# A change to a kernel

A Trainium2 kernel in Tile. Each change is traced through the code before it is run; then its result is given, and at the end why.

## The inputs

From the reference program:

~~~python
D_MODEL = 1024
BATCH = 1
SEQ = 1024
DEPTH = 1
DEC_BATCH = 8
DEC_SEQ = 1
PAST_LEN = 2048
PAGE_SIZE = 128
RW_HEADS = 8
RW_HEAD_DIM = 64
RW_WIDTH = RW_HEADS * RW_HEAD_DIM
DECAY_LORA = 64
ICLR_LORA = 64
GATE_LORA = 128
RW_COLS = 3 * RW_WIDTH + DECAY_LORA + ICLR_LORA + GATE_LORA
GN_EPS = 64e-5
MLA_HEADS = 8
QK_NOPE = 64
QK_ROPE = 32
V_HEAD = 64
Q_LORA = 384
KV_LORA = 256
MLA_COLS = Q_LORA + KV_LORA + QK_ROPE
ROPE_THETA = 10000.0
Q_BLOCK = 128
ATTN_SCALE = (QK_NOPE + QK_ROPE) ** -0.5
IN_COLS = RW_COLS + MLA_COLS + 2 * D_MODEL
N_EXPERTS = 64
TOP_K = 8
N_GROUPS = 8
TOPK_GROUPS = 4
EXPERT_FF = 256
SHARED_FF = 256
ROUTED_SCALE = 2.5
MOE_BLOCK = 128
DN_ALPHA = (2 * DEPTH) ** 0.25
DN_BETA = (8 * DEPTH) ** -0.25
LN_EPS = 1e-5
RMS_EPS = 1e-6
kernel_name = 'hybrid_rwkv7_mla_moe_decode_step'
~~~

The reference program's inputs, by name, type and shape:

~~~text
x_prompt: float32 [1, 1024, 1024]
x_sample: float32 [8, 1, 1024]
c_prompt: float32 [1, 1024]
c_sample: float32 [8, 1024]
cache_ckv: float32 [1, 160, 128, 256]
cache_krope: float32 [1, 160, 128, 32]
state_wkv: float32 [1, 8, 8, 64, 64]
state_shift: float32 [1, 8, 1792]
page_table: int32 [8, 16]
w_ada: float32 [1, 1024, 6144]
b_ada: float32 [1, 6144]
w_in: float32 [1, 1024, 4512]
mu_shift: float32 [1, 1792]
w_decay0: float32 [1, 512]
w_decay_up: float32 [1, 64, 512]
a0: float32 [1, 512]
w_iclr_up: float32 [1, 64, 512]
w_gate_up: float32 [1, 128, 512]
k_k: float32 [1, 512]
k_a: float32 [1, 512]
r_k: float32 [1, 512]
lnx_g: float32 [1, 512]
lnx_b: float32 [1, 512]
w_branch_a: float32 [1, 512, 1024]
g_qnorm: float32 [1, 384]
w_uq: float32 [1, 384, 768]
g_kvnorm: float32 [1, 256]
w_uk: float32 [1, 256, 512]
w_uv: float32 [1, 256, 512]
w_branch_b: float32 [1, 512, 1024]
w_out: float32 [1, 1024, 1024]
ln1_g: float32 [1, 1024]
ln1_b: float32 [1, 1024]
w_router: float32 [1, 1024, 64]
b_router: float32 [1, 64]
w_exp_gate: float32 [1, 64, 1024, 256]
w_exp_up: float32 [1, 64, 1024, 256]
w_exp_down: float32 [1, 64, 256, 1024]
w_sh_gate: float32 [1, 1024, 256]
w_sh_up: float32 [1, 1024, 256]
w_sh_down: float32 [1, 256, 1024]
ln2_g: float32 [1, 1024]
ln2_b: float32 [1, 1024]
~~~

## The kernel

This version passes the check below. Parts that the changes do not touch are left out, as marked.

~~~python
import math
from contextlib import ExitStack, nullcontext
import numpy as np
import concourse.bass as bass
import concourse.tile as tile
from concourse import mybir
F32 = mybir.dt.float32
F32R = mybir.dt.float32r
BF = mybir.dt.bfloat16
I32 = mybir.dt.int32
U32 = mybir.dt.uint32
AF = mybir.ActivationFunctionType
OP = mybir.AluOpType
AX = mybir.AxisListType
PSUM = bass.MemoryType.PSUM
DRAM = bass.MemoryType.DRAM
NT = 1032
# ... lines 18 to 24 left out
def layout_constants():
# ... lines 26 to 32 left out
    parts['eye64'] = (s == t)
# ... lines 34 to 59 left out
    early = ('ident', 'gmask', 'eye64', 'blk', 'sel8', 'sel8T', 'ones')
# ... lines 61 to 76 left out
STRIDE = 1160
# ... lines 78 to 100 left out
class Kern:
    def __init__(self, ctx, tc, I, O, dbg=None):
        self.ctx, self.tc, self.nc, self.I, self.O = ctx, tc, tc.nc, I, O
        self.dbg = dbg or (lambda *a: None)
        self.ident_n = 0
    def pool(self, name, bufs=1, space=None):
# ... lines 107 to 109 left out
    def c(self, name):
        late, o, w = COFF[name]
        return self.CN[late][:, o:o + w]
# ... lines 113 to 119 left out
    def banks(self, ctx, **n):
        self.bk = {k: ctx.enter_context(self.tc.tile_pool(name='ps' + k, bufs=v, space=PSUM, reuse_waits='tile'))
                   for k, v in n.items()}
    def ps(self, name, use='mm'):
        return self.bk[use].tile([128, 512], F32, tag=use, name=name)
    def tr(self, out, in_, n=None):
        k = in_.shape[0]
        b = in_.base_partition() if hasattr(in_, 'base_partition') else 0
        self.nc.tensor.transpose(out, in_, self.ident[b:b + k, b:b + k])
    def setup(self):
        nc = self.nc
        self.cc = self.ctx.enter_context(ExitStack())
        self.cp = self.cc.enter_context(self.tc.tile_pool(name='const', bufs=1, reuse_waits='tile'))
# ... lines 133 to 140 left out
    def vecs(self, pool):
        nc, I = self.nc, self.I
        rows = pool.tile([48, 128], F32, name='vrows')
        self.voff = {}
        o = 0
        for nm, n in (('mu_shift', 14), ('w_decay0', 4), ('a0', 4), ('k_k', 4), ('k_a', 4), ('r_k', 4),
                      ('lnx_g', 4), ('lnx_b', 4), ('g_qnorm', 3), ('g_kvnorm', 2)):
            nc.gpsimd.dma_start(rows[o:o + n, :], I[nm].rearrange("o (m p) -> (o m) p", p=128))
# ... lines 149 to 151 left out
        ps = self.ps('psv')
        self.tr(ps[:, 0:o], rows[:o, :])
        nc.vector.tensor_copy(self.VT[:, :o], ps[:, 0:o])
        self.omka = self.cp.tile([128, 4], F32, name='omka')
        nc.vector.tensor_scalar(self.omka, self.v('k_a', 0, 4), -1.0, 1.0, op0=OP.mult, op1=OP.add)
        self.nkkk = self.cp.tile([128, 4], F32, name='nkkk')
        nc.vector.tensor_scalar(self.nkkk, self.v('k_k', 0, 4), -1.0, None, op0=OP.mult)
        self.gL = self.cp.tile([128, 4, 16], F32, name='gL')
# ... lines 160 to 162 left out
    def ada_head(self, pool):
        nc, I = self.nc, self.I
# ... lines 165 to 170 left out
        ps = self.ps('psc').rearrange("p (k t) -> p k t", t=64)
        for k in range(8):
            self.tr(ps[:, k, :9], sg[:, k * 128:(k + 1) * 128])
# ... lines 174 to 178 left out
        nc, I = self.nc, self.I
# ... lines 180 to 186 left out
    def ada_bias(self, g, pool):
        nc = self.nc
        self.badd = pool.tile([128, 512], F32, tag='badd', name='badd', bufs=1)
        for q in range(4):
            o = g * 2048 + q * 512
            nc.gpsimd.dma_start(self.badd[32 * q:32 * q + 32, :], self.I['b_ada'][0:1, o:o + 512].to_broadcast([32, 512]))
        for q in range(4):
            if (g * 4 + q) // 2 in (1, 4):
                s = self.badd[32 * q:32 * q + 32, :]
                nc.gpsimd.tensor_scalar(s, s, 1.0, None, op0=OP.add)
    def ada_rows(self, g, pool):
        nc = self.nc
        nc.vector.tensor_add(self.badd, self.badd, self.pada)
        if g == 0:
            ps = self.ps('psmt')
            for j in range(4):
                self.tr(ps[:, j * 128:(j + 1) * 128], self.badd[:, j * 128:(j + 1) * 128])
# ... lines 204 to 210 left out
    def load_x(self, t, pool):
        nc, I = self.nc, self.I
# ... lines 213 to 221 left out
        for k in range(8):
            ps = self.ps(f'psx{t}{k}')
            for j in range(4):
                self.tr(ps[:, j * 128:(j + 1) * 128], self.xr[t - 3 + j][:, k * 128:(k + 1) * 128])
            if k % 2:
                nc.scalar.activation(xT[:, k], ps, AF.Copy)
            else:
                nc.vector.tensor_copy(xT[:, k], ps)
    def make_h(self, pool):
        nc, I = self.nc, self.I
        self.hh = self.hpool.tile([128, 8, NT], F32R, name='hh')
# ... lines 233 to 238 left out
        for k in range(8):
            self.tr(psx[:, k, :8], xs[:, k * 128:(k + 1) * 128])
        for half in range(2):
            for k in range(8):
                x = self.xT[half][:, k]
                cs = slice(half * 512, half * 512 + 512)
                nc.scalar.activation(self.hh[:, k, cs], x, AF.Identity, bias=sh(k), scale=sc(k))
                if k % 2:
                    nc.gpsimd.tensor_scalar(x, x, sc(k), sh(k), op0=OP.mult, op1=OP.add)
                else:
                    nc.vector.tensor_scalar(x, x, sc(k), sh(k), op0=OP.mult, op1=OP.add)
# ... lines 250 to 255 left out
    def win(self, cols, name, p, act=None):
        nc, I, pool = self.nc, self.I, self.wp
# ... lines 258 to 265 left out
        nc.scalar.activation(hi[:, :, :o], raw[:, :, :o], AF.Copy)
        nc.vector.tensor_sub(lo[:, :, :o], raw[:, :, :o], hi[:, :, :o].bitcast(F32))
        for c0, n in CH:
# ... lines 269 to 272 left out
            nc.scalar.activation(p[:o, c0:c0 + n], ps[:o, :n], act or AF.Copy)
# ... lines 274 to 285 left out
    def mix(self, p, i, pool, out=None):
# ... lines 287 to 292 left out
        if out is None:
            nc.vector.scalar_tensor_tensor(p, d, self.v('mu_shift', i), p, op0=OP.mult, op1=OP.add)
        else:
            o1, o2 = out
            nc.vector.scalar_tensor_tensor(o1, d[:, :NP].rearrange("p (c t) -> p c t", t=64), self.v('mu_shift', i),
                                           p[:, :NP].rearrange("p (c t) -> p c t", t=64), op0=OP.mult, op1=OP.add)
            nc.vector.scalar_tensor_tensor(o2, d[:, NP:], self.v('mu_shift', i), p[:, NP:], op0=OP.mult, op1=OP.add)
    def shift_state(self, pool):
        nc, I = self.nc, self.I
        ss = pool.tile([8, 1792], F32, tag='ss', name='ss', bufs=1)
        nc.scalar.dma_start(ss, I['state_shift'][0])
        ps = self.ps('psss').rearrange("p (k t) -> p k t", t=32)
        for k in range(14):
            self.tr(ps[:, k, :8], ss[:, k * 128:(k + 1) * 128])
# ... lines 307 to 309 left out
    def shift_out(self, pool):
        nc = self.nc
        so = pool.tile([9, 1792], F32, tag='ss', name='so', bufs=1)
        for g in range(4):
            n = min(4, 14 - g * 4)
            ps = self.ps(f'psso{g}')
            for j in range(n):
                self.tr(ps[:9, j * 128:(j + 1) * 128], self.plast[:, g * 4 + j, :])
            nc.scalar.activation(so[:, g * 512:g * 512 + n * 128], ps[:9, :n * 128], AF.Copy)
        nc.scalar.dma_start(self.O['shift_prompt'][0], so[0:1, :])
        nc.scalar.dma_start(self.O['shift_sample'][0], so[1:9, :])
    def stage_b(self, pool):
        nc, I = self.nc, self.I
# ... lines 323 to 341 left out
        for i in range(4):
# ... lines 343 to 345 left out
            sq = pool.tile([128, NT], F32, tag='tmp', name=f'sq{i}', bufs=6)
            nc.scalar.activation(sq, p, AF.Square, scale=self.v('k_k', i))
            sqs.append(sq)
        nin = pool.tile([8, NT], F32, tag='nin', name='nin', bufs=1)
        for c0, n in CH:
# ... lines 351 to 354 left out
            nc.vector.tensor_scalar(nin[:, c0:c0 + n], ps[0:8, :n], 1e-12, None, op0=OP.add)
# ... lines 356 to 366 left out
        for i in range(4):
# ... lines 368 to 370 left out
            avr = pool.tile([128, 16, 3, 64], F32, tag='avr', name=f'avr{i}', bufs=1)
            bk = pool.tile([128, 16, 2, 64], F32, tag='bk', name=f'bk{i}', bufs=1)
            sv = lambda j: self.sv[:, j, i, :]
            self.mix(vv, 8 + i, pool, out=(avr[:, :, 2, :], sv(5)))
# ... lines 375 to 385 left out
            nc.vector.tensor_tensor_scan(s1[:, :NP], rmask, s1[:, :NP], 0.0, op0=OP.mult, op1=OP.add)
# ... lines 387 to 390 left out
            nc.vector.tensor_copy(self.gL[:, i, :], ga[:, :, 64])
# ... lines 392 to 398 left out
            nc.vector.tensor_scalar(km, a, self.v('k_a', i), self.omka[:, i:i + 1], op0=OP.mult, op1=OP.add)
# ... lines 400 to 403 left out
            nc.vector.tensor_mul(avr[:, :, 1, :], c3(nkk[:, :NP]), ga[:, :, 0:64])
            nc.vector.tensor_mul(avr[:, :, 0, :], c3(r[:, :NP]), ga[:, :, 1:65])
# ... lines 406 to 411 left out
            for c0, n in CH:
                ps = self.ps('psb')
                nc.tensor.matmul(ps[:, :n], self.Lrk[:, i, :], r[:, c0:c0 + n], start=True, stop=True)
                nc.scalar.activation(bv[:, c0:c0 + n], ps[:, :n], AF.Copy)
            nc.vector.tensor_mul(c3(bv[:, :NP]), c3(bv[:, :NP]), avr[:, :, 2, :])
            nc.vector.tensor_mul(bv[:, NP:], bv[:, NP:], sv(5))
            nc.gpsimd.tensor_scalar(bv, bv, self.v('lnx_b', i), None, op0=OP.add)
            for t, d, odd in ((avr, self.avrD[i], (0, 2, 1)), (bk, self.bkD[i], (1, 0))):
# ... lines 420 to 423 left out
    def mla_in(self, pool, keep):
# ... lines 425 to 431 left out
        for tl, nm in ((q, 'g_qnorm'), (kv, 'g_kvnorm')):
# ... lines 433 to 435 left out
            for t in tl:
                sq = pool.tile([128, NT], F32, tag='sq', name='sqm', bufs=3)
                nc.scalar.activation(sq, t, AF.Square)
                sqs.append(sq)
            for c0, n in CH:
                ps = self.ps('psq')
                for j, sq in enumerate(sqs):
                    nc.tensor.matmul(ps[:, :n], self.c('ones'), sq[:, c0:c0 + n], start=(j == 0), stop=(j == len(tl) - 1))
# ... lines 444 to 448 left out
    def rw_load(self, i, pool):
        nc = self.nc
        avr = pool.tile([128, 16, 3, 64], F32, tag='avr2', name=f'avr2{i}', bufs=1)
        bk = pool.tile([128, 16, 2, 64], F32, tag='bk2', name=f'bk2{i}', bufs=1)
        for t, src in ((avr, self.avrD), (bk, self.bkD)):
            nc.sync.dma_start(t.rearrange("p (h c) a k -> p h (c a k)", h=4),
                              src[:, :, i * 4:i * 4 + 4].rearrange("h p c a k -> p h (c a k)"))
        return avr, bk
    def rw_gram(self, i, avr, bk, pool):
        nc = self.nc
        GB = pool.tile([128, 16, 2, 3, 64], F32, tag='G', name=f'G{i}', bufs=2)
        for p in range(4):
            ps = [self.ps(f'psg{hh}') for hh in range(2)]
            for j in range(8):
                c, hh = j // 2, j % 2
                r, x = slice(hh * 64, hh * 64 + 64), p * 4 + c
# ... lines 465 to 471 stand in the diff
        for b in range(2):
            for hh in range(2):
                o = hh * 64 + b * 32
                nc.sync.dma_start(self.ND[i][b].rearrange("(x h) s t -> h s x t", h=2)[hh],
                                  GB[o:o + 32, :, hh, 2, b * 32:b * 32 + 32])
        return GB
    def rw_trans(self, i, avr, bk, GB, pool):
        nc = self.nc
        AX = pool.tile([128, 16, 3, 64], F32, tag='AX', name=f'AX{i}', bufs=2)
        for p in range(4):
            x = slice(p * 4, p * 4 + 4)
            ps = self.ps('pst')
            for c in range(4):
                self.tr(ps[:, c * 128:(c + 1) * 128], avr[:, p * 4 + c, 1:3, :].rearrange("p a t -> p (a t)"))
            p4 = ps.rearrange("p (c h k) -> p c h k", c=4, h=2)
            nc.vector.tensor_copy(AX[0:64, x, 1:3, :], p4[0:64])
            nc.scalar.activation(AX[64:128, x, 0:2, :], p4[64:128], AF.Copy)
# ... lines 489 to 495 stand in the diff
        nt = pool.tile([128, 2048], F32, tag='solve', name=f'solve{i}', bufs=1)
        N = nt[:, 0:1024].rearrange("p (s t) -> p s t", t=32)
        Tf = nt[:, 1024:1536]
        T = Tf.rearrange("p (s t) -> p s t", t=32)
        tmp = nt[:, 1536:2048]
        for par in range(2):
            nc.sync.dma_start(nt[par * 64:par * 64 + 64, 0:1024], self.ND[i].rearrange("b n s t -> (b n) (s t)"))
        nc.gpsimd.memset(Tf, 0.0)
        for par in range(2):
            nc.gpsimd.memset(Tf[par * 64:par * 64 + 64, par:512:34], 1.0)
        for s in range(31):
            n, m = 31 - s, s // 2 + 1
            t3 = tmp[:, :m * n].rearrange("p (j t) -> p j t", t=n)
            nc.vector.tensor_tensor(t3, T[:, 0:m, s:s + 1].to_broadcast([128, m, n]),
                                    N[:, s, None, s + 1:].to_broadcast([128, m, n]), op=OP.mult)
            nc.vector.tensor_add(T[:, 0:m, s + 1:], T[:, 0:m, s + 1:], t3)
        nc.scalar.activation(tmp.rearrange("p (t s) -> p t s", s=16), T.rearrange("p s t -> p t s"), AF.Copy)
# ... lines 513 to 515 left out
    def rw_merge(self, i, GB, pool):
# ... lines 517 to 519 left out
        for hh in range(2):
# ... lines 521 to 526 left out
        ps = [self.ps('psy') for hh in range(2)]
        for x in range(16):
            for hh in range(2):
                o = hh * 64
                nc.tensor.matmul(ps[hh][o + 32:o + 64, x * 32:x * 32 + 32], GB[o:o + 32, x, hh, 2, 32:64], PY[o:o + 32, x, :],
                                 start=True, stop=True)
        for hh in range(2):
            o = hh * 64
            nc.scalar.activation(PY[o + 32:o + 64].rearrange("p x (s r) -> p x r s", r=2),
                                 ps[hh][o + 32:o + 64, :].rearrange("p (x r s) -> p x r s", r=2, s=16), AF.Copy)
        ps = [self.ps('psp') for hh in range(2)]
# ... lines 538 to 542 left out
        for hh in range(2):
            o = hh * 64
            nc.scalar.activation(T[o:o + 32, :, 32:64], ps[hh][o:o + 32, :].rearrange("p (a b) -> p a b", b=32), AF.Copy)
        return T
    def rw_x(self, i, GB, AX):
        nc = self.nc
        for g in range(2):
            for hh in range(2):
                ps = self.ps('psX')
                o, q = hh * 64, 64 - hh * 64
                for j in range(8):
                    x = g * 8 + j
                    nc.tensor.matmul(ps[o:o + 64, j * 64:(j + 1) * 64], GB[q:q + 64, x, hh, 2, :], AX[q:q + 64, x, 2 * hh, :],
                                     start=True, stop=True)
                nc.scalar.activation(AX[o:o + 64, g * 8:g * 8 + 8, 2 * hh, :], ps[o:o + 64, :].rearrange("p (x k) -> p x k", x=8),
# ... lines 558 to 565 stand in the diff
        for p in range(4):
            xs = slice(p * 4, p * 4 + 4)
            ps = [self.ps('psw') for hh in range(2)]
            for c in range(4):
                for hh in range(2):
                    r = slice(hh * 64, hh * 64 + 64)
                    nc.tensor.matmul(ps[hh][r, c * 128:(c + 1) * 128], T[r, p * 4 + c, :],
                                     AX[r, p * 4 + c, hh:hh + 2, :].rearrange("p a b -> p (a b)"), start=True, stop=True)
            for hh in range(2):
                r = slice(hh * 64, hh * 64 + 64)
                nc.scalar.activation(AX[r, xs, hh:hh + 2, :], ps[hh][r].rearrange("p (x a b) -> p x a b", x=4, a=2), AF.Copy)
            ps = [self.ps('psm') for hh in range(2)]
            for c in range(4):
                for hh in range(2):
                    r = slice(hh * 64, hh * 64 + 64)
                    nc.tensor.matmul(ps[hh][r, c * 128:(c + 1) * 128], AX[r, p * 4 + c, 1, :],
                                     GB[r, p * 4 + c, hh, 0:2, :].rearrange("p a b -> p (a b)"), start=True, stop=True)
            for hh in range(2):
                r = slice(hh * 64, hh * 64 + 64)
                m = MQ[r, xs].rearrange("p x a k -> p (x a k)")
                nc.vector.tensor_add(m, m, ps[hh][r])
# ... lines 587 to 631 stand in the diff
        for p in range(4):
            self.tr(ps[0:64, p * 128:(p + 1) * 128], St[:, p, 0, :])
        wk = pool.tile([128, 2, 512], F32, tag='OT', name='wk', bufs=1)[0:64, 0].rearrange("p (b c) -> p b c", c=64)
        nc.scalar.activation(wk.rearrange("p a b -> p (a b)"), ps[0:64, :], AF.Copy)
        nc.sync.dma_start(self.O['wkv_prompt'][0, 0].rearrange("h v k -> v h k"), wk)
    def rwkv(self, pool):
        F = lambda nm, shape: self.dr.tile(shape, F32, name=nm)
        self.ND = [F(f'ND{i}', [2, 32, 32, 32]) for i in range(4)]
        self.TD = [F(f'TD{i}', [2, 32, 32, 32]) for i in range(4)]
        self.PD = [F(f'PD{i}', [32, 32, 2, 16]) for i in range(4)]
        G, AX, MQ = {}, {}, {}
        def front(i):
            avr, bk = self.rw_load(i, pool)
            G[i] = self.rw_gram(i, avr, bk, pool)
            AX[i] = self.rw_trans(i, avr, bk, G[i], pool)
            MQ[i] = self.rw_mq(i, avr, pool)
            self.rw_x(i, G[i], AX[i])
            self.rw_solve(i, pool)
        def back(i):
            T = self.rw_merge(i, G[i], pool)
            self.rw_wu(i, G[i], AX[i], T, MQ[i], pool)
        St = pool.tile([128, 4, 4, 64], F32, tag='St', name='St', bufs=2)
        self.nc.gpsimd.memset(St[:, :, 0, :], 0.0)
        chain = lambda i: self.rw_chain(i, G[i], AX[i], MQ[i], St, pool)
        front(0)
        front(1)
        back(0)
        St = chain(0)
        back(1)
        front(2)
        St = chain(1)
        front(3)
        back(2)
        St = chain(2)
        back(3)
        St = chain(3)
        self.rw_state(St, pool)
    def rw_sample(self, pool):
        nc, I = self.nc, self.I
        rows = pool.tile([32, 5, 128], F32, tag='srow', name='srow', bufs=1)
        sD = self.dr.tile([4, 2, 5, 8, 64], F32, name='sD')
        for g, n in ((0, 4), (4, 1)):
            ps = self.ps(f'pssv{g}')
            for j in range(n):
                self.tr(ps[0:32, j * 128:(j + 1) * 128], self.sv[:, g + j, :, :].rearrange("p h b -> p (h b)"))
            nc.scalar.activation(rows[:, g:g + n, :].rearrange("p a b -> p (a b)"), ps[0:32, :n * 128], AF.Copy)
        for hp in range(4):
            for e in range(2):
                nc.scalar.dma_start(sD[hp, e].rearrange("j b k -> b j k"), rows[hp * 8:hp * 8 + 8, :, e * 64:e * 64 + 64])
        self.OD = self.dr.tile([NP, 512], F32, name='OD')
        self.oss = self.cp.tile([128, 9, 8], F32, name='oss')
        nc.gpsimd.memset(self.oss, 1.0)
        oS = pool.tile([128, 4, 8], F32, tag='soS', name='soS', bufs=1)
        sa = pool.tile([128, 4, 8], F32, tag='ssa', name='ssa', bufs=1)
        bc = lambda t: t[:, :, None].to_broadcast([128, 8, 64])
        for hp in range(4):
            S = pool.tile([128, 8, 64], F32, tag='sS', name='sS', bufs=1)
            for hh in range(2):
                nc.gpsimd.dma_start(S[hh * 64:hh * 64 + 64], I['state_wkv'][0, :, 2 * hp + hh].rearrange("b v k -> v b k"))
            V = pool.tile([128, 5, 8, 64], F32, tag='svb', name='svb', bufs=1)
            for hh in range(2):
                nc.gpsimd.dma_start(V[hh * 64:hh * 64 + 64].rearrange("p j b k -> p (j b k)"),
                                    sD[hp, hh:hh + 1].rearrange("o j b k -> o (j b k)").to_broadcast([64, 2560]))
            tmp = pool.tile([128, 8, 64], F32, tag='stmp', name='stmp', bufs=1)
            nc.vector.tensor_mul(tmp, S, V[:, 2])
            nc.vector.tensor_reduce(sa[:, hp], tmp, axis=AX.X, op=OP.add)
            nc.vector.tensor_mul(S, S, V[:, 4])
            nc.vector.tensor_mul(tmp, V[:, 3], bc(sa[:, hp]))
            nc.vector.tensor_add(S, S, tmp)
            nc.vector.tensor_mul(tmp, V[:, 1], bc(self.sv[:, 5, hp, :]))
            nc.vector.tensor_add(S, S, tmp)
            for hh in range(2):
                nc.gpsimd.dma_start(self.O['wkv_sample'][0, :, 2 * hp + hh].rearrange("b v k -> v b k"), S[hh * 64:hh * 64 + 64])
            nc.vector.tensor_mul(tmp, S, V[:, 0])
            nc.vector.tensor_reduce(oS[:, hp, :], tmp, axis=AX.X, op=OP.add)
        self.oSD = self.dr.tile([128, 4, 8], F32, name='oSD')
        nc.gpsimd.dma_start(self.oSD, oS)
    def orow(self, dt):
        return self.op.tile([128, NT], dt, tag='o', name='o', bufs=4)
    def rw_sample_rows(self, pool):
        nc = self.nc
        self.o8D = self.dr.tile([8, 512], F32, name='o8D')
        t = pool.tile([128, NT], F32, tag='qT', name='osr', bufs=2)
        oS, o8 = t[:, 0:32], t[0:8, 32:544]
        nc.sync.dma_start(oS, self.oSD.rearrange("p a b -> p (a b)"))
# ... lines 717 to 724 stand in the diff
        wgu = pool.tile([128, 512], F32, name='wgu')
        sxg = pool.tile([128, NT], F32, name='sxg')
        rs = pool.tile([128, 9, 8], F32, name='ors')
        nc.vector.tensor_scalar(rs, self.oss, 1.0 / 64, 64e-5, op0=OP.mult, op1=OP.add)
        nc.scalar.activation(rs, rs, AF.Sqrt)
        nc.vector.reciprocal(rs, rs)
        O = []
        for t in range(9):
            n = 128 if t < 8 else 8
            o = pool.tile([128, 512], F32, tag='oin', name=f'oin{t}', bufs=4)
            nc.sync.dma_start(o[:n], self.OD[t * 128:t * 128 + 128] if t < 8 else self.o8D)
            v = o[:n].rearrange("p (h v) -> p h v", h=8)
            (nc.gpsimd if t % 3 == 2 else nc.vector).tensor_tensor(v, v, rs[:n, t, :, None].to_broadcast([n, 8, 64]), op=OP.mult)
            O.append(o)
            if t == 3:
                self.OT = [self.orow(F32) for i in range(4)]
                for i in range(4):
                    nc.sync.dma_start(self.OT[i], self.bvD[i])
                nc.sync.dma_start(wgu, self.I['w_gate_up'][0])
                nc.sync.dma_start(sxg, self.sxgD)
            if t % 4 == 3 or t == 8:
                c0 = t // 4 * 512
                w = min(512, NT - c0)
                s = slice(c0, c0 + w)
                for i in range(4):
                    ps = self.ps('psot')
                    for j in range(-(-w // 128)):
                        self.tr(ps[:, j * 128:j * 128 + n], O[c0 // 128 + j][:n, i * 128:(i + 1) * 128])
                    d = self.OT[i][:, s]
                    nc.vector.scalar_tensor_tensor(d, ps[:, :w], self.v('lnx_g', i), d, op0=OP.mult, op1=OP.add)
# ... lines 755 to 758 left out
        nc, I = self.nc, self.I
# ... lines 760 to 777 left out
    def mla_k(self, kv, kr, pool):
        nc, O = self.nc, self.O
# ... lines 780 to 784 left out
        for q in range(1, 4):
            nc.scalar.activation(self.krT[q * 32:q * 32 + 32, :], self.krT[0:32, :], AF.Copy)
        self.ckvS = self.pp.tile([8, 256], F32, name='ckvS')
        for g in range(9):
            n = 128 if g < 8 else 8
            s = slice(g * 128, g * 128 + n)
            ps = self.ps('psck')
            for j in range(2):
                self.tr(ps[:n, j * 128:(j + 1) * 128], kv[j][:, s])
            self.tr(ps[:n, 256:288], self.krT[0:32, s])
            if g < 8:
                rw = pool.tile([128, 288], F32, tag='ckr', name='ckr', bufs=2)
                nc.vector.tensor_copy(rw, ps[:, :288])
                nc.sync.dma_start(O['ckv_prompt'][0, 0, s, :], rw[:, 0:256])
                nc.sync.dma_start(O['krope_prompt'][0, 0, s, :], rw[:, 256:288])
            else:
# ... lines 801 to 803 left out
                nc.sync.dma_start(O['ckv_sample'].rearrange("o b s c -> (o b s) c"), self.ckvS)
                nc.sync.dma_start(O['krope_sample'].rearrange("o b s c -> (o b s) c"), rw)
        self.kT = [self.pp.tile([128, NP], F32, name=f'kT{j}') for j in range(4)]
        for j in range(4):
            r = slice(64, 128) if j % 2 == 0 else slice(0, 64)
            nc.scalar.activation(self.kT[j][r, :], self.krT[r, 0:NP], AF.Copy)
# ... lines 810 to 813 left out
    def mla_rope(self, X, q, pool):
# ... lines 815 to 818 left out
        for c0, n in CH:
            ps = self.ps('psqr')
            for k in range(3):
                self.mm3(ps[:, :n], [w[:, k, X, :, :].rearrange("p a b -> p (a b)") for w in self.wqr],
                         [t[:, c0:c0 + n] for t in q[k]], k == 0, k == 2)
            nc.scalar.activation(t0[:, c0:c0 + n], ps[:, :n], AF.Copy)
            nc.vector.tensor_mul(t1[:, c0:c0 + n], ps[:, :n], self.cosT[:, c0:c0 + n])
        d = self.dr.tile([4, 4, 16, NT], F32, name=f'swapD{X}')
# ... lines 827 to 830 left out
        nc.vector.tensor_add(self.qrot[:, X, :], t1[:, NP:], t2[:, NP:])
        return t1, t2
    def mla_v(self, kv, pool):
        nc = self.nc
        for t in range(8):
# ... lines 836 to 838 left out
            V = pool.tile([128, 512], F32, tag='V', name=f'V{t}', bufs=2)
            nc.scalar.activation(V, ps, AF.Copy)
            nc.sync.dma_start(self.vD[:, :, t * 128:(t + 1) * 128].rearrange("h p c -> p h c"),
                              V.rearrange("p (h c) -> p h c", h=4))
    def mla_heads(self, hp, q, kv, rope, pool):
# ... lines 844 to 854 left out
        for c0, n in CH:
# ... lines 856 to 859 left out
            nc.scalar.activation(qT[0][0:64, c0:c0 + n], ps[0:64, :n], AF.Copy)
# ... lines 861 to 864 left out
        for c in range(2):
            s = slice(c * 512, c * 512 + 512)
# ... lines 867 to 869 left out
            nc.scalar.activation(kE[0:64, s], ps[0:64, :], AF.Copy)
# ... lines 871 to 874 left out
    def mla_scores(self, qt, qT, kT, rinv, pool):
# ... lines 876 to 888 left out
        for j, (c0, n, ps) in enumerate(sc):
            nc.vector.tensor_reduce(st[:, j:j + 1], ps[:, :n], axis=AX.X, op=OP.max)
# ... lines 891 to 895 left out
        for j, (c0, n, ps) in enumerate(sc):
            nc.scalar.activation(p[:, c0:c0 + n], ps[:, :n], AF.Exp, bias=st[:, 2:3], scale=SCALE, accum_out=st[:, 4 + j:5 + j])
            pt = self.ps('pspt', 'at')
            for u in range(0, n, 128):
                self.tr(pt[:, u:u + 128], p[:, c0 + u:c0 + u + 128])
            dst = pT[:, c0 // 128:(c0 + n) // 128, :].rearrange("p a b -> p (a b)")
            if j == 0:
                nc.scalar.activation(dst, pt[:, :n], AF.Copy)
            else:
                nc.vector.tensor_copy(dst, pt[:, :n])
# ... lines 906 to 909 left out
    def mla_attn(self, hp, qt, qT, kT, V, pool):
# ... lines 911 to 914 left out
        nc.vector.tensor_copy(rr.rearrange("p (e v) -> p e v", e=2), ri[:, :, None].to_broadcast([128, 2, 64]))
        ps = self.ps('pspv', 'at')
# ... lines 917 to 920 left out
        self.tr(ps[:, 128:256], rr)
        rT = pool.tile([128, 128], F32, tag='rT', name='rT', bufs=2)
        nc.scalar.activation(rT, ps[:, 128:256], AF.Copy)
# ... lines 924 to 959 left out
            V = pool.tile([128, 8, 128], F32, tag='V', name=f'Va{hp}', bufs=1)
# ... lines 961 to 970 left out
    def page_rows(self, pool):
        nc, I = self.nc, self.I
        idx = self.pidx = self.cp.tile([128, 2, 8], I32, name='pidx')
        idf = pool.tile([128, 2, 8], F32, name='pidf')
        for j in range(2):
            for g in range(8):
                src = I['page_table'][:, 8 * j + g]
                nc.scalar.dma_start(idx[g * 16:g * 16 + 16, j, :], src[None, :].to_broadcast([16, 8]))
        nc.vector.tensor_copy(idf, idx)
        nc.vector.tensor_scalar(idf, idf, 16.0, self.c('p16'), op0=OP.mult, op1=OP.add)
        nc.vector.tensor_copy(idx, idf)
    def sample_queries(self, pool):
# ... lines 983 to 986 left out
        for hp in range(0, 4, 2):
            ps = self.ps('psuk')
            for j in range(4):
                self.tr(ps[:, j * 128:(j + 1) * 128], self.wuk[:, j % 2, (hp + j // 2) * 128:(hp + j // 2 + 1) * 128])
            nc.scalar.activation(ukT[:, hp:hp + 2, :].rearrange("p a b -> p (a b)"), ps, AF.Copy)
        qlT = pool.tile([128, 512], F32, tag='V', name='qlT', bufs=2).rearrange("p (c b h) -> p c b h", c=2, b=8)
        nc.gpsimd.memset(qlT, 0.0)
        pq = [self.ps(f'psql{e}', 'mm') for e in range(2)]
        for hp in range(4):
            for e in range(2):
                r = slice(e * 64, e * 64 + 64)
# ... lines 998 to 1008 left out
        for X in range(2):
            bd = pool.tile([128, 32], F32, tag='krs', name='bd', bufs=1).rearrange("p (a b) -> p a b", a=4)
            nc.vector.tensor_tensor(bd, self.qrot[:, X, None, :].to_broadcast([128, 4, 8]),
                                    self.c('qmask')[:, :, None].to_broadcast([128, 4, 8]), op=OP.mult)
            nc.tensor.matmul(pr[:, X * 32:X * 32 + 32], self.c('rep32'), bd.rearrange("p a b -> p (a b)"),
                             start=True, stop=True)
            for qd in range(4):
                nc.vector.tensor_copy(qrS[:, :, 4 * X + QUAD[qd]], pr[:, X * 32 + qd * 8:X * 32 + qd * 8 + 8])
        nc.sync.dma_start(self.qlD, qlT)
        nc.sync.dma_start(self.qrD, qrS)
    def mla_sample(self, pool):
        nc, I = self.nc, self.I
# ... lines 1021 to 1042 left out
        def front(b):
            pg, kp = [], []
            for j in range(2):
                a = pool.tile([128, 8, 256], F32, tag='pg', name=f'pg{b}{j}', bufs=PG)
                nc.gpsimd.indirect_dma_start(out=a.rearrange("p t c -> p (t c)"), out_offset=None, in_=ckv_rows,
                                             in_offset=bass.IndirectOffsetOnAxis(ap=idx[:, j, b:b + 1], axis=0))
                k = pool.tile([128, 256], F32, tag='kp', name=f'kp{b}{j}', bufs=PG)
                nc.gpsimd.indirect_dma_start(out=k, out_offset=None, in_=kr_rows,
                                             in_offset=bass.IndirectOffsetOnAxis(ap=idx[:, j, b:b + 1], axis=0))
# ... lines 1052 to 1056 left out
            for q in range(4):
                self.tr(ps[:, q * 128:(q + 1) * 128], kp[q // 2][:, (q % 2) * 128:(q % 2) * 128 + 128])
            nc.vector.tensor_copy(kt4.rearrange("p a b -> p (a b)"), ps)
            ckT = [pool.tile([128, 4, 512], F32, tag='ckT', name=f'ckT{ct}', bufs=2) for ct in range(2)]
            for q in range(4):
                for ct in range(2):
                    ps = self.ps('psct', 'at')
                    for u in range(4):
                        self.tr(ps[:, u * 128:(u + 1) * 128], blk(q, u)[:, ct * 128:(ct + 1) * 128])
                    if ct:
                        nc.scalar.activation(ckT[ct][:, q, :], ps, AF.Copy)
# ... lines 1068 to 1070 left out
            R = [slice(32 * q, 32 * q + 32) for q in range(4)]
            for ct in range(2):
                for q in range(4):
                    nc.tensor.matmul(sc[R[q], :], qlT[:, ct, b, :], ckT[ct][:, q, :], start=(ct == 0), stop=False,
                                     skip_group_check=True)
            for u in range(4):
                for q in range(4):
                    a3 = nc.tensor.matmul(sc[R[q], u * 128:(u + 1) * 128], qbd[:, u, b, :], kt4[:, q, :], start=False,
                                     stop=(u == 3), skip_group_check=True)
            self.scored.append(a3)
            return blk, sc
        def back(b, blk, sc):
            nc.vector.tensor_reduce(mls[:, 0, b:b + 1], sc, axis=AX.X, op=OP.max)
# ... lines 1084 to 1088 left out
            for u in range(4):
                self.tr(ps[:, u * 128:(u + 1) * 128], p[:, u * 128:(u + 1) * 128])
            nc.vector.tensor_copy(pT.rearrange("p a b -> p (a b)"), ps)
            po = self.ps('pso', 'at')
# ... lines 1093 to 1095 left out
            nc.scalar.activation(oP[:, b, :], po[:, 0:256], AF.Copy)
# ... lines 1097 to 1115 left out
        ps = self.ps('psml', 'at')
        for j in range(3):
            self.tr(ps[0:8, j * 128:(j + 1) * 128], mls[:, j, :])
# ... lines 1119 to 1121 left out
        nc.vector.tensor_reduce(mx, ml[:, 0, :].rearrange("p (q h) -> p h q", q=4), axis=AX.X, op=OP.max)
        nc.vector.tensor_tensor(mx, mx, ml[:, 2, 0:32], op=OP.max)
        w = t_swt
        bm = lambda n: mx[:, None, :].to_broadcast([8, n, 32])
# ... lines 1126 to 1131 left out
        nc.vector.tensor_reduce(sm, ml[:, 1, :].rearrange("p (q h) -> p h q", q=4), axis=AX.X, op=OP.add)
        nc.vector.tensor_add(sm, sm, w[:, 128:160])
        nc.vector.reciprocal(sm, sm)
        nc.vector.tensor_tensor(v(w), v(w), sm[:, None, :].to_broadcast([8, 5, 32]), op=OP.mult)
        ps = self.ps('pswt', 'at')
        self.tr(ps[:, 0:8], w[:, 0:128])
        dg = t_sdg
        nc.vector.tensor_tensor(dg, self.ident[0:8, 0:8, None].to_broadcast([8, 8, 8]),
                                w[:, None, 128:136].to_broadcast([8, 8, 8]), op=OP.mult)
# ... lines 1141 to 1143 left out
        nc.vector.tensor_tensor(oP, oP, wT[:, :, None].to_broadcast([128, 8, 256]), op=OP.mult)
        olT = t_olT
        wn = ps[:, 64:128].rearrange("p (b h) -> p b h", b=8)
        for ct in range(2):
            nc.vector.tensor_tensor(olT[:, ct], wn, self.kvS[:, ct, :, None].to_broadcast([128, 8, 8]), op=OP.mult)
        ps = self.ps('psol', 'at')
# ... lines 1150 to 1154 left out
        ps = self.ps('psov', 'at')
# ... lines 1156 to 1161 left out
    def split(self, hi, lo, src, act=True):
        nc = self.nc
        if act:
            nc.scalar.activation(hi, src, AF.Copy)
        else:
            nc.vector.tensor_copy(hi, src)
        self.last_split = nc.vector.tensor_sub(lo, src, hi.bitcast(F32))
    def src_parts(self, hi, lo, src):
        self.nc.scalar.activation(hi, src, AF.Copy)
        self.nc.vector.tensor_sub(lo, src, hi.bitcast(F32))
    def branch(self, wname, gate0, parts, chunks, pool, done):
        nc, I = self.nc, self.I
# ... lines 1174 to 1179 left out
        def one(m, c0, n):
            s = slice(c0, c0 + n)
# ... lines 1182 to 1194 left out
    def parts_of(self, chunks, rows):
        parts = {}
        for c0, n in chunks:
            parts[c0] = []
            for k in range(4):
                p = [self.op.tile([128, BC[0][1]], F32R, tag='p', name='op' + c, bufs=OP_)[:, :n] for c in 'hl']
                for f, src in rows(k):
# ... lines 1202 to 1242 left out
        nc, I = self.nc, self.I
# ... lines 1244 to 1249 left out
        V = nc.vector
# ... lines 1251 to 1256 left out
        for j, src in enumerate((I['ln1_g'], I['ln1_b'], self.modD[2, 0:1], self.modD[1, 0:1])):
# ... lines 1258 to 1305 left out
        nc, I = self.nc, self.I
# ... lines 1307 to 1315 left out
        V = self.nc.vector
# ... lines 1317 to 1329 left out
    def tail(self, t, pool):
        nc, I = self.nc, self.I
# ... lines 1332 to 1335 left out
        src = I['x_prompt'][0, r0:r0 + n, :] if t < 8 else I['x_sample'].rearrange("b o d -> (b o) d")
# ... lines 1337 to 1383 left out
        V = nc.vector
        ps = self.ps('psrt')
# ... lines 1386 to 1448 left out
    def rank(self, pool):
        nc = self.nc
        V = nc.vector
        ps = self.ps('pscnt')
# ... lines 1453 to 1463 left out
        V.tensor_reduce(rk, a, axis=AX.X, op=OP.add)
# ... lines 1465 to 1472 left out
        ps = self.ps('psek')
# ... lines 1474 to 1479 left out
        ps = self.ps('psei')
# ... lines 1481 to 1483 left out
        self.rows = pool.tile([64, STRIDE, 2], F32, name='trows')
# ... lines 1485 to 1490 left out
        V = nc.vector
# ... lines 1492 to 1496 left out
        V.tensor_scalar(nb, ov, 0.0, None, op0=OP.is_gt)
# ... lines 1498 to 1502 left out
        one = pool.tile([128, 64], F32, name='one64')
        V.memset(one, 1.0)
        V.tensor_tensor_scan(cum, one, nb, 0.0, op0=OP.mult, op1=OP.add)
# ... lines 1506 to 1529 left out
    def lists(self, pool):
        nc = self.nc
        V = nc.vector
        rows = self.rows
# ... lines 1534 to 1549 left out
        ps = self.ps('psrh')
# ... lines 1551 to 1554 left out
        ps = self.ps('psrw')
# ... lines 1556 to 1559 left out
    def ffn_load(self, src, pool, between=None):
# ... lines 1561 to 1578 left out
    def part(self, src, pool, tag, bufs):
        shape = list(src.shape)
        hi = pool.tile(shape, F32R, tag=tag + 'h', name=tag + 'h', bufs=bufs)
        lo = pool.tile(shape, F32R, tag=tag + 'l', name=tag + 'l', bufs=bufs)
        self.split(hi, lo, src)
        return hi, lo
    def gather_x(self, C, idx, out, pool):
        nc = self.nc
        h4 = self.h2D.rearrange("n (q c) -> (n q) c", q=4)
        for j in range(-(-C // 128)):
            n = min(128, C - j * 128)
            G = -(-n // 32)
            X = self.gpool.tile([128, 4, 256], F32, tag='xg', name='xg', bufs=self.nb['xg'])
# ... lines 1592 to 1594 left out
            dst = out(j, G * 32)
# ... lines 1596 to 1598 left out
    def x_parts(self, C, idx, pool):
        xh = pool.tile([128, 8, self.nb['w']], F32R, tag='xh', name='xh', bufs=1)
        xl = pool.tile([128, 8, self.nb['w']], F32R, tag='xl', name='xl', bufs=1)
        new = lambda j, n: pool.tile([128, 8, 128], F32, tag='xt', name='xt', bufs=self.nb['xt'])[:, :, :n]
# ... lines 1603 to 1632 left out
        hh, hl = self.hT_parts(pool)
        hs = []
        ps = [self.ps('psup') for _ in range(4)]
# ... lines 1636 to 1651 left out
        hh, hl = self.hT_parts(pool)
# ... lines 1653 to 1677 left out
        hh, hl = self.hT_parts(pool)
# ... lines 1679 to 1697 left out
        py = self.ps('psy', 'y')
# ... lines 1699 to 1720 left out
        ps = self.ps('psup')
# ... lines 1722 to 1768 left out
        big, row, mid, few = kinds
# ... lines 1770 to 1795 left out
    def moe(self, pool):
# ... lines 1797 to 1810 left out
        def rows(q):
# ... lines 1812 to 1830 left out
        V = nc.vector
# ... lines 1832 to 1868 left out
    def final(self, pool):
        nc, I, O = self.nc, self.I, self.O
        V = nc.vector
        T = lambda nm, w=1024, bufs=3: pool.tile([128, w], F32, tag=nm, name=nm, bufs=bufs)
        for t in range(9):
# ... lines 1874 to 1914 left out
            dst = O['y_prompt'][0, r0:r0 + n, :] if t < 8 else O['y_sample'].rearrange("b o d -> (b o) d")
            nc.sync.dma_start(dst, u[:n])
def layer(tc, I, O, dbg=None):
# ... lines 1918 to 1967 left out
            K.op = o.enter_context(sb('OT'))
# ... lines 1969 to 2030 left out
def kernel(**inputs):
# ... lines 2032 to 2034 left out
    arrays, I, O = {}, {}, {}
    for name in _INS + list(_CONST):
        a = np.ascontiguousarray(_CONST[name] if name in _CONST else inputs[name])
        arrays[f"in_{name}_dram"] = a
        I[name] = nc.dram_tensor(f"in_{name}_dram", a.shape, mybir.dt.from_np(a.dtype), kind="ExternalInput").ap()
    for name, shape in _OUTS:
        O[name] = nc.dram_tensor(f"out_{name}_dram", shape, F32, kind="ExternalOutput").ap()
# ... lines 2042 to 2045 left out
~~~

## The check

Each version is built for the chip and then run in the instruction-level simulator with its race detector on. The run must end, and the outputs must be finite and agree with the reference within bounds. A version can fail by a data race, a semaphore race, a deadlock, NaN or inf, wrong values, a read of memory that it has not written, or a refusal by the build. The simulator fills memory that was never written with NaN and refuses most reads of bytes that still belong to an earlier tile. Tile gives a tile its slot at its first write; tiles of one tag take their slots in the order in which the code first writes them, while other ready work may be reordered; a deadlock over slots is found when the kernel is built. The race detector takes semaphore waits and drains, with what follows from them, as order. Queue order serves between TensorE's matmuls and transposes, except in the row-tile case below; on another engine it does not order a compute instruction's write after an earlier compute instruction's read, whatever the distance. It also counts as data races, when nothing orders them, two engines on one PSUM bank and 32-partition quadrant, reads included; two matmuls from different row tiles of one tiling mode into one bank and quadrant; and two Pool instructions in which different Q7 cores both read or both write the same 16 partitions, the cores being counted from each operand's start partition. A wait on an engine's compute instruction covers its earlier compute instructions. Most reads of SBUF or PSUM bytes last written under another tensor's name are refused, padding included.

## Change 1, to the kernel above

~~~diff
--- before.py
+++ after.py
@@ -465,7 +465,7 @@
                 nc.tensor.matmul(ps[hh][:, c * 128:(c + 1) * 128].rearrange("p (a t) -> p a t", a=2), bk[r, x].rearrange("p a t -> p (a t)"),
                                  avr[r, x, 0:hh + 2:hh + 1, :], start=True, stop=True)
             for hh in range(2):
-                nc.vector.tensor_tensor(GB[:, p * 4:p * 4 + 4, hh, 1:3, :],
+                nc.vector.tensor_tensor(GB[:, p * 4:p * 4 + 4, hh, 1 - hh:3:1 + hh, :],
                                         ps[hh].rearrange("p (j a t) -> p j a t", j=4, a=2),
                                         self.c('gmask').rearrange("p (a t) -> p a t", a=2)[:, None].to_broadcast([128, 4, 2, 64]),
                                         op=OP.mult)
@@ -489,7 +489,8 @@
             ps = self.ps('pst2')
             for c in range(4):
                 self.tr(ps[:, c * 128:(c + 1) * 128], bk[:, p * 4 + c].rearrange("p a t -> p (a t)"))
-            nc.scalar.activation(GB[:, x, :, 0, :], ps.rearrange("p (c h k) -> p c h k", c=4, h=2), AF.Copy)
+            nc.scalar.activation(GB[:, x].rearrange("p c h a k -> p c (h a) k")[:, :, 0:5:4, :],
+                                 ps.rearrange("p (c h k) -> p c h k", c=4, h=2), AF.Copy)
         return AX
     def rw_solve(self, i, pool):
         nc = self.nc
@@ -558,8 +559,10 @@
                                      AF.Copy)
     def rw_mq(self, i, avr, pool):
         MQ = pool.tile([128, 16, 2, 64], F32, tag='MQ', name=f'MQ{i}', bufs=2)
-        self.nc.gpsimd.tensor_copy(MQ[:, :, 0, :], self.c('eye64')[:, None, :].to_broadcast([128, 16, 64]))
-        self.nc.gpsimd.tensor_copy(MQ[:, :, 1, :], avr[:, :, 0, :])
+        for hh in range(2):
+            r = slice(hh * 64, hh * 64 + 64)
+            self.nc.gpsimd.tensor_copy(MQ[r, :, hh, :], self.c('eye64')[r, None, :].to_broadcast([64, 16, 64]))
+            self.nc.gpsimd.tensor_copy(MQ[r, :, 1 - hh, :], avr[r, :, 0, :])
         return MQ
     def rw_wu(self, i, GB, AX, T, MQ, pool):
         nc = self.nc
@@ -587,45 +590,51 @@
     def rw_chain(self, i, GB, AX, MQ, St, pool):
         nc = self.nc
         new = pool.tile([128, 4, 4, 64], F32, tag='St', name=f'St{i}', bufs=2)
+        O = pool.tile([128, 2, 512], F32, tag='OT', name=f'O{i}', bufs=1)
+        half = lambda hh: slice(hh * 64, hh * 64 + 64)
+        head = lambda ps, hh, p: ps[:, hh * 256 + p * 64:hh * 256 + p * 64 + 64]
+        v3 = lambda ps, rows, hh: ps[half(rows), hh * 256:hh * 256 + 256].rearrange("t (p v) -> t p v", p=4)
+        def free(c):
+            ps = self.ps('chain')
+            for hh in range(2):
+                for p in range(4):
+                    x = p * 4 + c
+                    nc.tensor.matmul(head(ps, hh, p), GB[:, x, hh, 0:2, :].rearrange("s a t -> s (a t)"),
+                                     AX[:, x, 2 * hh, :], start=hh + p == 0, stop=False, skip_group_check=True)
+            return ps
+        ps = free(0)
         for c in range(4):
-            ps = self.ps('chain')
-            for p in range(4):
-                x = p * 4 + c
-                for hh in range(2):
-                    r = slice(hh * 64, hh * 64 + 64)
-                    o = ps[r, p * 64:p * 64 + 64]
-                    nc.tensor.matmul(o, GB[:, x, hh, 0, :], AX[:, x, 2 * hh, :], start=True, stop=False)
-                    nc.tensor.matmul(o, MQ[r, x, 0, :], St[r, p, c, :], start=False, stop=True)
+            after = free(c + 1) if c < 3 else None
+            for hh in range(2):
+                for p in range(4):
+                    r = half(hh)
+                    nc.tensor.matmul(head(ps, hh, p), MQ[r, p * 4 + c].rearrange("k a t -> k (a t)"), St[r, p, c, :],
+                                     start=False, stop=hh + p == 4, skip_group_check=True)
             dst = St[:, :, c + 1, :] if c < 3 else new[:, :, 0, :]
-            nc.vector.tensor_tensor(dst, ps[:, 0:256].rearrange("p (a b) -> p a b", a=4),
-                                    self.gL[:, :, i * 4 + c, None].to_broadcast([128, 4, 64]), op=OP.mult)
-        O = pool.tile([128, 2, 512], F32, tag='OT', name=f'O{i}', bufs=1)
-        for hh in range(2):
-            ps = self.ps('pso')
-            r = slice(hh * 64, hh * 64 + 64)
-            for c in range(4):
-                for p in range(4):
-                    x, u = p * 4 + c, c // 2
-                    o = ps[c % 2 * 64:c % 2 * 64 + 64, (u * 4 + p) * 64:(u * 4 + p) * 64 + 64]
-                    nc.tensor.matmul(o, GB[:, x, hh, 1, :], AX[:, x, 2 * hh, :], start=True, stop=False)
-                    nc.tensor.matmul(o, MQ[r, x, 1, :], St[r, p, c, :], start=False, stop=True)
-            self.rw_center(ps, O.rearrange("t u (p h v) -> t h u p v", p=4, h=2)[:, hh],
-                           self.oss[:, i * 2:i * 2 + 2].rearrange("t u (p h) -> t h u p", h=2)[:, hh], pool)
+            for hh in range(2):
+                r = half(hh)
+                nc.vector.tensor_tensor(dst[r], v3(ps, hh, hh), self.gL[r, :, i * 4 + c, None].to_broadcast([64, 4, 64]),
+                                        op=OP.mult)
+            for hh in range(2):
+                nc.scalar.activation(O[half(c % 2), c // 2].rearrange("t (p h v) -> t h p v", p=4, h=2)[:, hh],
+                                     v3(ps, 1 - hh, hh), AF.Copy)
+            if c % 2:
+                self.rw_center(O[:, c // 2], O[:, c // 2], self.oss[:, i * 2 + c // 2], pool)
+            ps = after
         with self.tc.issue_after(nc.sync.dma_start(self.OD[i * 256:(i + 1) * 256].rearrange("(u p) n -> p u n", u=2), O).ins):
             self.zero_some(7)
         return new
-    def rw_center(self, ps, dst, ss, pool):
+    def rw_center(self, src, dst, ss, pool):
         V = self.nc.vector
         n = ss.shape[0]
-        v4 = lambda a: a[:n].rearrange("t (u p v) -> t u p v", u=2, p=4)
+        v3 = lambda a: a[:n].rearrange("t (h v) -> t h v", h=8)
         m = pool.tile([128, 8], F32, tag='om', name='om', bufs=1)
-        m4 = m[:n].rearrange("t (u p) -> t u p", u=2)
-        V.tensor_reduce(m4, v4(ps), axis=AX.X, op=OP.add)
+        V.tensor_reduce(m[:n], v3(src), axis=AX.X, op=OP.add)
         V.tensor_scalar(m[:n], m[:n], -1.0 / 64, None, op0=OP.mult)
-        V.tensor_tensor(dst, v4(ps), m4[:, :, :, None].to_broadcast([n, 2, 4, 64]), op=OP.add)
+        V.tensor_tensor(v3(dst), v3(src), m[:n, :, None].to_broadcast([n, 8, 64]), op=OP.add)
         sq = pool.tile([128, 512], F32, tag='osq', name='osq', bufs=1)
-        self.nc.scalar.activation(v4(sq), dst, AF.Square)
-        V.tensor_reduce(ss, v4(sq), axis=AX.X, op=OP.add)
+        self.nc.scalar.activation(sq[:n], dst[:n], AF.Square)
+        V.tensor_reduce(ss, v3(sq), axis=AX.X, op=OP.add)
     def rw_state(self, St, pool):
         nc = self.nc
         ps = self.ps('psst')
@@ -717,8 +726,7 @@
         ps = self.ps('psos')
         for i in range(4):
             self.tr(ps[0:8, i * 128:(i + 1) * 128], oS[:, i * 8:i * 8 + 8])
-        self.rw_center(ps, o8.rearrange("t (u p v) -> t u p v", u=2, p=4),
-                       self.oss[0:8, 8].rearrange("t (u p) -> t u p", u=2), pool)
+        self.rw_center(ps, o8, self.oss[0:8, 8], pool)
         nc.sync.dma_start(self.o8D, o8)
     def rw_out(self, pool):
         nc = self.nc
~~~

### Trace

1. The hunks.
- `rw_gram`: the masked product goes to `GB[..., hh, 1-hh:3:1+hh, :]`; SBUF tag 'G'.
- `rw_trans`: the transposed `bk` goes to flat slots `0:5:4` of `(h a)` in `GB`.
- `rw_mq`: the GpSimd copies into `MQ` are split by partition half; slots swapped for hh=1.
- `rw_chain`: state and output matmuls merge into one PSUM tile `self.ps('chain')` (tag 'mm') per chunk c. M grows from 64 to 128, `start` sits on one matmul, the next chunk's `free` is issued early, evacuation is by VectorE and ScalarE.
- `rw_center`: takes `src` as 8 heads of 64; tags 'om', 'osq'.
- `rw_sample_rows`: the call follows the new signature.

2. `GB` slots. hh=0: slice `1:3:1` gives slots 1,2. hh=1: `0:3:2` gives 0,2. Both have two elements, matching `a=2`. Flat `0:5:4` gives 0 = (h0,a0) and 4 = (h1,a1). So h0 holds [bkT, gram0, gram1] and h1 holds [gram0, bkT, gram1]. All six slots are written on 128 partitions; slot 2, read by `rw_x`, `rw_merge` and the `ND` DMA, is unchanged. No NaN is left in `GB`.

3. `MQ` slots. r=0:64: slot 0 eye, slot 1 `avr[...,0]`. r=64:128: slot 1 eye, slot 0 `avr`. `rw_wu` adds `AX^T @ GB[r, x, hh, 0:2]` to `MQ[r, xs]`: for hh=1 the order is [gram0, bkT], added to [avr, eye]. Previously eye paired with bkT and avr with gram0; the pairing survives.

4. Pool cores in `rw_mq`. The check counts cores from each operand's start partition. Copies with r=0:64 put cores 0-3 on partitions 0-63; copies with r=64:128 put cores 0-3 on 64-127. Both writers of one half use the same mapping. Could slot reuse mix them? `MQ` bufs=2: MQ2 takes MQ0's slot with the same halves. The reads are another matter: `eye64[64:128]` is now read by cores 0-3, consistently at every i; other Pool readers of partitions 64-127 are not traced here. Between these copies the printed lines give no conflict.

5. Values in the chain. `free(c)` writes `head(ps,hh,p)`, columns hh*256+p*64, from 0:64 (hh=0,p=0) to 448:512 (hh=1,p=3), all 128 partitions. lhsT is [128,128]; for hh=0 rows 0:64 are the state term and 64:128 the output term; for hh=1 the reverse. `start=hh + p == 0` is set once. The Trainium skill, "PSUM — Partial Sum Buffer", states that a first matmul clears the written bits of the whole bank on the quadrants it writes, and later groups on disjoint columns then overwrite. Here M=128 covers all four quadrants, so the other seven overwrite and the `MQ` matmuls accumulate. `free(c+1)` goes to a different live tile, hence a different bank. `v3(ps, hh, hh)` picks the state, `v3(ps, 1-hh, hh)` the output. The arithmetic agrees with the old code.

6. PSUM slots. Two 'mm' tiles are live at once in the chain; `rw_gram` already holds two (`psg0`, `psg1`) of tag 'mm'. At c=0, `free(1)` needs a second slot while `ps` of c=0 awaits its `MQ` matmuls; earlier holders release independently. At c=1, `free(2)` needs c=0's slot, released after reads that depend only on earlier matmuls. No cycle forms.

7. Row tiles of the `MQ` matmuls. `nc.tensor.matmul(head(ps, hh, p), MQ[r, p * 4 + c]..., St[r, p, c, :], start=False, ...)`. With `r = half(hh)`: hh=0 takes K from partitions 0:64, hh=1 from 64:128; lhsT is [64,128] in both. The output `head(...)` spans partitions 0:128 of the one tile `ps`. At c=0 TensorE issues hh=0, p=0..3 into columns 0:256, then straight away hh=1, p=0..3 into columns 256:512. One bank, quadrants 0-3 for both, row tiles (0,0) and (64,0) of the same 64×128 mode. Do they conflict? The same PSUM page states that different row tiles may not use one bank at the same time, that software must synchronise them, and that such writes into one bank and quadrant raise a collision. The check says queue order does not serve across row tiles.

8. What could order them? Matmul (hh=0,p=3) and (hh=1,p=0) are neighbours on TensorE: `free(c+1)` is issued before both. A wait would help only if it followed from the hh=0 matmul. The inputs of the hh=1 matmul are `MQ[64:128]` (VectorE add in `rw_wu`) and `St[64:128, p, 0]` (the `memset`), both produced before any chain matmul. At c=1 its input `St[64:128, :, 1]` comes from the VectorE multiply of c=0, which covers c=0's matmuls but not c=1's hh=0 ones. The columns are disjoint, so no data dependence links the pair, and Tile gives two TensorE instructions on one bank queue order only.

9. Comparison with the old code. There the K=64 matmul of hh wrote `ps[r, ...]`: hh=0 on quadrants 0-1, hh=1 on quadrants 2-3, disjoint. The output part took a fresh `self.ps('pso')` per hh. `rw_gram`, `rw_merge`, `rw_wu` also give each hh its own tile. The change removes both separations; the pair in step 7 is an unordered same-bank, same-quadrant write on every c, first at i=0, c=0.

10. Evacuation. VectorE reads rows 0:64 columns 0:256 and rows 64:128 columns 256:512; ScalarE reads rows 64:128 columns 0:256 and rows 0:64 columns 256:512. Same bank and quadrants, two engines, one tile: Tile serialises such pairs within a tensor. The hh=0 VectorE read against hh=1 matmuls is serialised likewise. The ScalarE copy shifts partitions by 64 for half of the cases, both starts on quadrant boundaries, as with the `krT` copies; the Trainium skill does not say more on it.

11. `rw_center`. For c=1, `O[:, 0]` is complete: rows 0:64 from c=0, rows 64:128 from c=1, both hh. Layout (p h v) gives head index 2p+h, matching `oss[:, i*2 + c//2]`, indices 0..7; the sample call uses 8. In-place add has identical in and out patterns; both inputs start at partition 0. In the sample call `ps[:8]` is fully written by four transposes, 512 columns. These close.

12. Weighing. Layouts, accumulation bits and slots hold. `skip_group_check=True` covers the interleaved groups. A build refusal is not indicated by the printed lines. The row-tile pair of steps 7-9 occurs on every schedule, at the first chain step. The forecast is a data race reported as a PSUM bank conflict between the hh=0 and hh=1 `MQ` matmuls.

Verdict before the run: it fails with a data race (chance of passing: 10 in 100).

### Result

The version failed with a data race.

~~~text
PsumBankConflict: PSUM bank conflict (core 0): PE WRITE(chain_5584) and the earlier PE WRITE(chain_5584) both use PSUM bank 0, partitions 0-31, and nothing orders them: the earlier instruction is PE instruction #3713 and engine PE is only synchronized with PE instructions through #3684. PSUM collision: two Tensor Engine matmuls from different row tiles (stationary operands at SBUF partitions 0 and 64, tiling mode 64x128) write the same PSUM bank quadrant (partitions 0-127 and 0-127) without ordering. The PE array runs different row tiles of one tiling mode concurrently; on trn2 this is NRT error 1004 (PSUM_COLLISION) at 4 or more fp32 columns per matmul and silently wrong sums at 1-2 columns.
Prior Instruction I-5605 :  PE Matmult out=[dt.float32@chain_5584_set+192:[[512, 128], [1, 64]]] in=[dt.float32@St_4946_set+768:[[1024, 64], [1, 64]], dt.float32@MQ0_5058_set+1536:[[2048, 64], [1, 128]]] start_tensor_calc=False stop_tensor_calc=False tile_size=(64, 128) tile_position=(0, 0) 
Current Instruction I-5606 :  PE Matmult out=[dt.float32@chain_5584_set+256:[[512, 128], [1, 64]]] in=[dt.float32@St_4946_set+65536:[[1024, 64], [1, 64]], dt.float32@MQ0_5058_set+131072:[[2048, 64], [1, 128]]] start_tensor_calc=False stop_tensor_calc=False tile_size=(64, 128) tile_position=(64, 0) 
~~~

## Trying a fix

Steps 7 to 9 found this. I-5605 is the `hh=0, p=3` `MQ` matmul, position (0, 0), offset 192; I-5606 is `hh=1, p=0`, position (64, 0), offset 256; both write `chain_5584`. A repair must supply one PSUM tile per `hh`, keeping merged matmuls and early `free`.

~~~diff
--- before.py
+++ after.py
@@ -593,13 +593,13 @@
         O = pool.tile([128, 2, 512], F32, tag='OT', name=f'O{i}', bufs=1)
         half = lambda hh: slice(hh * 64, hh * 64 + 64)
-        head = lambda ps, hh, p: ps[:, hh * 256 + p * 64:hh * 256 + p * 64 + 64]
-        v3 = lambda ps, rows, hh: ps[half(rows), hh * 256:hh * 256 + 256].rearrange("t (p v) -> t p v", p=4)
+        head = lambda ps, hh, p: ps[hh][:, p * 64:p * 64 + 64]
+        v3 = lambda ps, rows, hh: ps[hh][half(rows), 0:256].rearrange("t (p v) -> t p v", p=4)
         def free(c):
-            ps = self.ps('chain')
+            ps = [self.ps('chain') for hh in range(2)]
             for hh in range(2):
                 for p in range(4):
                     x = p * 4 + c
                     nc.tensor.matmul(head(ps, hh, p), GB[:, x, hh, 0:2, :].rearrange("s a t -> s (a t)"),
-                                     AX[:, x, 2 * hh, :], start=hh + p == 0, stop=False, skip_group_check=True)
+                                     AX[:, x, 2 * hh, :], start=p == 0, stop=False, skip_group_check=True)
             return ps
         ps = free(0)
@@ -610,5 +610,5 @@
                     r = half(hh)
                     nc.tensor.matmul(head(ps, hh, p), MQ[r, p * 4 + c].rearrange("k a t -> k (a t)"), St[r, p, c, :],
-                                     start=False, stop=hh + p == 4, skip_group_check=True)
+                                     start=False, stop=p == 3, skip_group_check=True)
             dst = St[:, :, c + 1, :] if c < 3 else new[:, :, 0, :]
             for hh in range(2):
~~~

Each tile now receives only one K=64 row tile, and `start` at `p == 0` clears each bank once. Up to four chain tiles are wanted at once, but with only two slots the current `MQ` matmuls and reads can still finish and release them before the next `free`, so no slot cycle is expected. The risk left is a fault hidden later, in the evacuation, `rw_center` or the split Pool copies. A pass is likely. Chance of passing: 85 in 100.

The patched version passed the check.

The run confirms that one `chain` tile per `hh` closes the row-tile race, with no slot deadlock and no second fault; the patched version was not run on a chip. The patch cures the fault: the heads' matmuls write different banks. The sentence that a repair must supply one PSUM tile per `hh` is too strong: a wait between the two heads' matmuls on one tile would also meet the rule. The patch gives up the single tile per chunk, so each chunk takes two PSUM tiles with 256 columns used in each. How far `free(c + 1)` runs ahead rests on the unprinted 'mm' count.

## Why change 1 failed

The rule that decides the case is in the Trainium skill, "PSUM — Partial Sum Buffer": different row tiles of one tiling mode must not write one bank and quadrant unsynchronised. Before the change, the state matmuls wrote `ps[r, ...]`, disjoint quadrants per head, and the output matmuls took one `pso` tile per `hh`. A chip would be harmed too: that page reports error 1004 at 4 or more fp32 columns, and these matmuls write 64.

The trace in hindsight. The forecast was right, and steps 7 to 9 decided it: the pair, the tiling mode and the first chain step are as the run reports.

Step 4 did not trace other Pool readers of partitions 64-127. Step 6 argued from two 'mm' slots, a count that is not printed. Step 8's "both produced before any chain matmul" holds for code order at i=0 only: from i=1 on, `St[:, :, 0]` is the tile that the previous chain returned, and for i=1 `back(1)` comes after `chain(0)`. Execution order is not shown. Step 12's "on every schedule" goes beyond the run, which shows one pair in one schedule.

The first run settles that the build accepted the kernel as changed, with no slot deadlock. The patched version keeps the slot layouts, the early `free` and the partition-shifted ScalarE copy, and sets `start` once per tile. Its pass supports steps 2 and 3, step 5's overwriting and accumulating, and step 10's partition-shifted copy in the simulator. In the patched version up to four chain tiles are wanted at once where step 6 had two, and the build found no deadlock; the run does not show how many were live.

To carry over. When a change widens the output of matmuls that use only part of the array's rows, or merges their PSUM tiles into one, check whether matmuls from different row tiles of one tiling mode (here operands at partitions 0 and 64) now write the same bank and quadrant with no wait that orders them. Disjoint columns and queue order do not separate them.
